# Attention, MLP, embedding gates and mLSTM layers with streamed split weights

A Trainium2 kernel in Tile, and a series of changes to it. Each change is traced through the code, then its result is given.

The kernel streams 138 weight units of 2,048 columns through three `raw` buffers; ScalarE and VectorE split each into `hi` and `lo` parts that TensorE multiplies with split activations into `psa` accumulators. A Python counter, `clock`, advances one slot per 512 weight columns: `open_slot` issues splits ahead of use and loads one unit per four slots, and `close_slot` runs the work that `at` has queued for that slot. Attention, the MLPs, the gates and the mLSTM are interleaved with the weight stream in this way. Row scales come from `rstd_rows`, which hands out its `rb` tile at once and fills it six slots later in `finish`; in `gate` and the `B_XM` stream, `late` holds back the readers until then. SBUF pools open and close per phase, and the build derives the semaphores from the order in which the code reads and writes each tile.

## The kernel

This version passes the check below.

~~~python
from contextlib import ExitStack
import numpy as np
import concourse.bass as bass
import concourse.bacc as bacc
import concourse.tile as tile
from concourse import mybir
from concourse.bass_utils import run_bass_kernel_spmd
F32 = mybir.dt.float32
F32R = mybir.dt.float32r
I32 = mybir.dt.int32
AF = mybir.ActivationFunctionType
ALU = mybir.AluOpType
AX = mybir.AxisListType
PSUM = bass.MemoryType.PSUM
D, S, P = 1024, 256, 128
KT = D // P
FF = 4 * D
NI = 2 * D
H, HD = 16, 64
GROUPS = ((128, 1), (512, 4), (2048, 16))
BH = 4
EPS = 1e-6
BIG = 1e30
RSQRT_MAGIC = 1597463007.0
UC = 2048
HU = 1024
SC = 384
PI = np.array([16 * c + 4 * b + a for a in range(4) for b in range(4) for c in range(16)])
def _blocks(no, ks, first=2):
    os = [tuple(range(first))] + [(o,) for o in range(first, no)]
    return [(b, list(ks)) for b in os]
def _pairs(no, ks):
    return [((o, o + 1), list(ks)) for o in range(0, no, 2)]
def _qkv():
    out = []
    for qt in range(4):
        out += [(qt, ("qk", g)) for g in range(3)] + [(qt, ("v", 0))]
        if qt % 2 == 0:
            out.append((qt, ("v", 2)))
    return out
def _tiles(blocks):
    return [(o, k) for b, ks in blocks for k in ks for o in b]
B_PROJ = _pairs(8, range(2))
B_WOA = _blocks(8, range(6))
B_WOB = _blocks(8, range(6, 8))
B_W1 = _blocks(32, range(8))
B_W2 = _blocks(8, range(32), 1)
B_GATE = _blocks(8, range(8))
B_XM = _blocks(16, range(8))
B_Z = _blocks(4, range(8), 1)
B_WD = (_blocks(8, range(8)), _blocks(8, range(8)))
SEQ = {}
UNITS = []
def _add(name, n):
    SEQ[name] = len(UNITS)
    UNITS.extend([name] * n)
_add("qkv", 36)
_add("proj0", 1)
_add("woA", 3)
_add("woB", 1)
_add("w1_0", 16)
_add("w2_0", 16)
_add("gate0", 4)
_add("xm", 8)
CORE = (("z0", 2), ("z1", 2), ("z2", 2), ("z3", 2), ("wd0", 4), ("proj1", 1), ("wd1", 4))
for _n, _w in CORE:
    _add(_n, _w)
_add("w1_1", 16)
_add("w2_1", 16)
_add("gate1", 4)
NU = len(UNITS)
PCOL = {}
_pc = 0
for _n, _w in (("gA", 8), ("gM0", 8), ("gM1", 8), ("gP0", 8), ("gP1", 8), ("gB", 8), ("qg", 3), ("kg", 3), ("isl", 8),
               ("bg", 8), ("cb", 16), ("hg", 16), ("sk", 16), ("cw", 64), ("wq", 64), ("wk", 64), ("wv", 64)):
    PCOL[_n] = (_pc, _w)
    _pc += _w
NP = _pc
RCOL = {"wkr": (0, 256), "g0": (256, 512), "g1": (768, 512), "g2": (1280, 512)}
NR = 1792
CCOL = {"tri": (0, 128), "mA": (128, 256), "m32": (384, 32)}
NC_ = 416
def _consts():
    c = np.zeros((P, NC_), np.float32)
    i = np.arange(P)
    c[:, 0:128] = i[:, None] <= i[None, :]
    c[:, 128:384] = np.where(np.arange(256)[None, :] < i[:, None], BIG, 0.0)
    c[:, 384:416] = (i[:, None] // 4) == np.arange(32)[None, :]
    nd = np.full((P, 2, SC), -BIG, np.float32)
    for c4 in range(4):
        t4 = PI[c4 * 64:(c4 + 1) * 64]
        dist = t4[:, None] - np.concatenate([PI, t4, t4])[None, :]
        g = np.repeat([0, 2, 1] if c4 % 2 else [0, 1, 2], [256, 64, 64])[None, :]
        win = np.array([w for w, _ in GROUPS])[g]
        dil = np.array([d for _, d in GROUPS])[g]
        ok = (dist >= 0) & (dist <= win) & (dist % dil == 0)
        nd[c4 % 2 * 64:c4 % 2 * 64 + 64, c4 // 2] = np.where(ok, -dist, -BIG)
    return c, nd.reshape(P, 2 * SC), np.eye(P, dtype=np.float32)
def build(tc, a):
    nc = tc.nc
    ctx = ExitStack()
    with ctx:
        _build(ctx, tc, nc, a)
def _build(ctx, tc, nc, a):
    def pool(n, b=1, c=ctx, **k):
        if "space" not in k:
            k["reuse_waits"] = "tile"
        return c.enter_context(tc.tile_pool(name=n, bufs=b, **k))
    base = pool("base")
    rawp, hip, lop = pool("raw", 3), pool("hi", 3 * UC // HU), pool("lo", 3 * UC // HU)
    psa = pool("psa", 3, space=PSUM)
    pst = pool("pst", 2, space=PSUM)
    pss = pool("pss", 2, space=PSUM)
    psm = pool("psm", 1, space=PSUM)
    act = nc.scalar.activation
    dve = nc.vector
    mm = nc.tensor.matmul
    BACK = 100
    raw, hi, lo = {}, {}, {}
    def dma(u):
        if u < NU:
            raw[u] = rawp.tile([P, UC], F32, name="raw")
            nc.sync.dma_start(raw[u], a["w"][u])
    def split(u, c, n=2, back=BACK):
        if u >= NU:
            return
        t = u, c * 512 // HU
        if c * 512 % HU == 0:
            hi[t] = hip.tile([P, HU], F32R, name="hi")
            lo[t] = lop.tile([P, HU], F32R, name="lo")
        s = slice(c * 512, (c + n) * 512)
        d = slice(c * 512 % HU, c * 512 % HU + n * 512)
        with tc.high_priority(offset=-back):
            act(hi[t][:, d], raw[u][:, s], AF.Copy)
            dve.tensor_tensor(lo[t][:, d], raw[u][:, s], hi[t][:, d], op=ALU.subtract)
    def parts(p, name, *shape, **k):
        t = p.tile([P, 2, *shape], F32R, name=name, **k)
        return [t, t[:, 0], t[:, 1]]
    def weights(u, c, w):
        n, c = (u, c // HU), c % HU
        return hi[n][:, c:c + w], lo[n][:, c:c + w]
    WARM = 9
    LQ, LS, LD = 6, 10, 4
    fill = {}
    clock = [0]
    ahead = [6]
    lead = [LQ]
    LV = 6
    LT = 3
    PX = 30
    SA = 2
    SB = 6
    GT, HS, HO = (4, 6, 7), (6, 12, 18, 24), (0, 2, 5, 7)
    ST0 = 3.5
    ST1 = 1
    TQ = 4
    TA = (12, 7)
    def at(slot, f, *args):
        fill.setdefault(slot, []).append((f, args))
    def open_slot():
        u, c = divmod(clock[0], 4)
        while ahead[0] + 2 <= clock[0] + lead[0]:
            ahead[0] += 2
            split(*divmod(ahead[0], 4))
        if c == 0:
            dma(u + LD)
        return u, c
    def close_slot():
        for f, args in fill.pop(clock[0], []):
            f(*args)
        clock[0] += 1
    xctx0 = ExitStack()
    x = pool("x0", c=xctx0, side="right").tile([P, KT, S], F32, name="x")
    prm = base.tile([P, NP], F32, name="prm")
    ident = base.tile([P, P], F32, name="ident")
    ones = base.tile([P, P], F32, name="ones")
    dve.memset(ones, 1.0)
    nc.sync.dma_start(prm, a["prm"])
    for u in range(2):
        raw[u] = rawp.tile([P, UC], F32, name="raw")
        for j in range(4):
            if u == 0:
                nc.sync.dma_start(x[:, 2 * j:2 * j + 2], a["x"][:, 2 * j:2 * j + 2])
            nc.sync.dma_start(raw[u][:, j * 512:(j + 1) * 512], a["w"][u, :, j * 512:(j + 1) * 512])
    nc.sync.dma_start(ident, a["eye"])
    first = base.tile([P, 1], F32, name="first")
    act(first, ones[:, 0:1], AF.Exp)
    warm = psm.tile([P, 512], F32, name="sm")
    for _ in range(WARM):
        mm(warm[:, 0:128], ones, ones, start=True, stop=True)
    def pr(n):
        o, w = PCOL[n]
        return prm[:, o:o + w]
    hA = parts(base, "h", KT, S)
    sqp = pool("sq", 2)
    class Stats:
        def __init__(self):
            self.n = 0
        def add(self, xp):
            t = sqp.tile([P, 512], F32, name="sqa" if self.n == 0 else "sqt", bufs=1)
            act(t, xp.rearrange("p a b -> p (a b)"), AF.Square)
            if self.n == 0:
                self.acc = t
            else:
                dve.tensor_tensor(self.acc, self.acc, t, op=ALU.add)
            self.n += 1
        def total(self):
            self.s = sqp.tile([P, S], F32, name="ssum", bufs=1)
            dve.tensor_tensor(self.s, self.acc[:, 0:256], self.acc[:, 256:512], op=ALU.add)
            self.ps = psm.tile([P, 512], F32, name="sm")
            for b in range(2):
                mm(self.ps[:, 256 + b:257 + b], self.s[:, b * P:(b + 1) * P], ones[:, 0:1], start=True, stop=True)
        def ms_eps(self):
            v = sqp.tile([P, 2], F32, name="v")
            dve.tensor_scalar(v, self.ps[:, 256:258], 1.0 / D, EPS, op0=ALU.mult, op1=ALU.add)
            return v
    def rsqrt(y, v, shape):
        t = sqp.tile(shape, F32, name="rt")
        dve.tensor_scalar(y.bitcast(I32), v.bitcast(I32), -0.5, RSQRT_MAGIC, op0=ALU.mult, op1=ALU.add)
        for _ in range(3):
            dve.tensor_tensor(t, y, y, op=ALU.mult)
            dve.scalar_tensor_tensor(t, t, -0.5, v, op0=ALU.mult, op1=ALU.mult)
            dve.scalar_tensor_tensor(y, t, 1.5, y, op0=ALU.add, op1=ALU.mult)
    def spread(ps, col, out):
        dg = sqp.tile([P, 2, P], F32, name="dg", bufs=1)
        for b in range(2):
            dve.tensor_scalar(dg[:, b], ident, col[:, b:b + 1], None, op0=ALU.mult)
        for b in range(2):
            mm(ps[:, b * P:(b + 1) * P], ones, dg[:, b], start=True, stop=True)
        act(out, ps[:, 0:256], AF.Copy)
    def scaled(h, k, xk, g):
        act(h[1][:, k], xk, AF.Copy, scale=g[:, k:k + 1])
        dve.scalar_tensor_tensor(h[2][:, k], xk, g[:, k:k + 1], h[1][:, k], op0=ALU.mult, op1=ALU.subtract)
    def rstd_rows(st, power):
        rb = sqp.tile([P, S], F32, name="rb")
        def finish():
            v = st.ms_eps()
            r = sqp.tile([P, 2], F32, name="r")
            if power == 2:
                dve.reciprocal(r, v)
            else:
                rsqrt(r, v, [P, 2])
            spread(st.ps, r, rb)
        at(clock[0] + SA, st.total)
        at(clock[0] + SB, finish)
        return rb
    def stream(blocks, h, done):
        i = 0
        for os, ks in blocks:
            accs = [psa.tile([P, 2, S], F32, name="acc") for _ in os]
            for k in ks:
                for q, o in enumerate(os):
                    if i % 4 == 0:
                        u, c = open_slot()
                    wh, wl = weights(u, (i % 16) * P, P)
                    acc, first, last = accs[q], k == ks[0], k == ks[-1]
                    mm(acc.rearrange("p a b -> p (a b)"), wh, h[0][:, :, k], start=first, stop=False, skip_group_check=True)
                    mm(acc[:, 0], wl, h[1][:, k], start=False, stop=last, skip_group_check=True)
                    if last:
                        done(o, acc)
                    if i % 4 == 3:
                        close_slot()
                    i += 1
    def stream_pairs(blocks, h, done):
        i = 0
        for os, ks in blocks:
            acc = psa.tile([P, 2, S], F32, name="acc")
            for k in ks:
                for q, o in enumerate(os):
                    if i % 4 == 0:
                        u, c = open_slot()
                    wh, wl = weights(u, (i % 16) * P, P)
                    first, last = k == ks[0] and q == 0, k == ks[-1]
                    mm(acc[:, q], wh, h[1][:, k], start=first, stop=False, skip_group_check=True)
                    mm(acc[:, q], wh, h[2][:, k], start=False, stop=False, skip_group_check=True)
                    mm(acc[:, q], wl, h[1][:, k], start=False, stop=last, skip_group_check=True)
                    if last and q == 1:
                        done(os, acc)
                    if i % 4 == 3:
                        close_slot()
                    i += 1
    def late(t0, f, *args):
        if clock[0] > t0 + SB:
            f(*args)
        else:
            at(t0 + SB, f, *args)
    def whole(out, acc):
        act(out, acc[:, 1], AF.Copy)
        dve.tensor_tensor(out, out, acc[:, 0], op=ALU.add)
    actx = ExitStack()
    atp = pool("attn", c=actx)
    nd = atp.tile([P, 2, SC], F32, name="nd")
    nc.sync.dma_start(nd, a["nd"].rearrange("p (b n) -> p b n", b=2))
    dma(2)
    dma(3)
    st = Stats()
    for j in range(4):
        for k in (2 * j, 2 * j + 1):
            scaled(hA, k, x[:, k], pr("gA"))
        split(0, j, 1, 0)
    for j in range(4):
        split(1, j, 1, 0)
    for j in range(4):
        st.add(x[:, 2 * j:2 * j + 2])
    hW = [atp.tile([P, KT, P], F32R, name=f"hW{n}") for n in "hl"]
    epsx = atp.tile([P, 2], F32, name="epsx")
    rx = atp.tile([P, 4], F32, name="rx")
    kg = atp.tile([P, 3], F32, name="kg")
    kgain = atp.tile([P, 3, 8], F32, name="kgain")
    dve.scalar_tensor_tensor(kg, pr("qg"), HD ** -0.5, pr("kg"), op0=ALU.mult, op1=ALU.mult)
    for g in range(3):
        dve.tensor_scalar(kgain[:, g], pr("isl"), kg[:, g:g + 1], None, op0=ALU.mult)
    def first_stats():
        st.total()
        sw = atp.tile([P, P], F32, name="sw")
        dve.tensor_copy(sw[:, 0:64], st.s[:, 192:256])
        dve.tensor_copy(sw[:, 64:128], st.s[:, 0:64])
        for n, t in ((2, st.s[:, 64:192]), (3, sw)):
            mm(st.ps[:, 256 + n:257 + n], t, ones[:, 0:1], start=True, stop=True)
        v = atp.tile([P, 4], F32, name="v4")
        dve.tensor_scalar(v, st.ps[:, 256:260], 1.0 / D, EPS, op0=ALU.mult, op1=ALU.add)
        dve.tensor_scalar(epsx, v[:, 0:2], EPS, None, op0=ALU.mult)
        rsqrt(rx, v, [P, 4])
    def wrap():
        for n in range(2):
            act(hW[n][:, :, 0:64], hA[n + 1][:, :, 192:256], AF.Copy)
            act(hW[n][:, :, 64:128], hA[n + 1][:, :, 0:64], AF.Copy)
    at(0, first_stats)
    at(8, wrap)
    pj = base.tile([P, KT, S], F32, name="pj")
    rep = pj.rearrange("p a b -> p (a b)")[:, 0:NR]
    mcomp = base.tile([P, 16, 4], F32, name="mcomp")
    wgX = base.tile([P, 16, 8], F32, name="wgX")
    wgM = base.tile([P, 16, 8], F32, name="wgM")
    def small_products():
        nc.sync.dma_start(rep, a["rep"])
        wq, wk, wv = (pr(n).rearrange("p (k j) -> p k j", j=4) for n in ("wq", "wk", "wv"))
        t2 = atp.tile([P, 16, 8], F32, name="t2")
        def contract(out, w, name, n, add=None):
            o, c = RCOL[name]
            r = rep[:, o:o + c].rearrange("p (k n j) -> p k n j", n=n, j=4)
            t = atp.tile([P, 16, 8, 4], F32, name="ct")[:, :, :n]
            for k in range(0, 16, 8):
                nc.gpsimd.tensor_tensor(t[:, k:k + 8], w[:, k:k + 8, None, :].to_broadcast([P, 8, n, 4]),
                                        r[:, k:k + 8], op=ALU.mult)
            for j in range(2):
                nc.gpsimd.tensor_tensor(t[:, :, :, j], t[:, :, :, j], t[:, :, :, j + 2], op=ALU.add)
            nc.gpsimd.tensor_tensor(out, t[:, :, :, 0], t[:, :, :, 1], op=ALU.add)
            if add is not None:
                nc.gpsimd.tensor_tensor(add, add, out, op=ALU.add)
        for n, c in enumerate(((mcomp, wq, "wkr", 4), (wgX, wq, "g0", 8), (t2, wk, "g1", 8, wgX), (wgM, wv, "g2", 8))):
            at(clock[0] + 4 * n + 1, contract, *c)
    at(44, small_products)
    oT = parts(atp, "oT", KT, S)
    QT, KTt, VT = {}, {}, {}
    STAT = {}
    def qk_stats(b, acc):
        sq = atp.tile([P, 8, HD], F32, name="sqh")
        act(sq, acc.rearrange("p (h d) -> p h d", d=HD), AF.Square)
        if b == 0:
            STAT["ss"] = atp.tile([P, 2, 8], F32, name="ss", bufs=2)
        dve.tensor_reduce(STAT["ss"][:, b], sq, axis=AX.X, op=ALU.add)
    def qk_norm(accs):
        v = atp.tile([P, 2, 8], F32, name="vqk", bufs=2)
        dve.scalar_tensor_tensor(v, STAT["ss"], 1.0 / HD, epsx[:, :, None].to_broadcast([P, 2, 8]), op0=ALU.mult, op1=ALU.add)
        f = atp.tile([P, 2, 8], F32, name="fqk", bufs=2)
        rsqrt(f, v, [P, 2, 8])
        n = atp.tile([P, 2, 512], F32, name="nqk")
        for b in range(2):
            dve.tensor_tensor(n[:, b].rearrange("p (h d) -> p h d", d=HD), accs[b].rearrange("p (h d) -> p h d", d=HD),
                              f[:, b, :, None].to_broadcast([P, 8, HD]), op=ALU.mult)
        return n
    def qk_turn(qt, g, ty, n):
        ps = pst.tile([P, 2, S], F32, name="tp")
        for pair in range(2):
            for b in range(2):
                nc.tensor.transpose(ps[:, pair, b * P:(b + 1) * P], n[:, b, ty * 256 + pair * P:ty * 256 + (pair + 1) * P], ident)
        t = [atp.tile([P, 2, S], F32R if g == 0 else F32, name=f"t{ty}{g}{n}", bufs=2) for n in ("hl" if g == 0 else "h")]
        if ty == 0:
            act(t[0], ps, AF.Copy)
            if g == 0:
                dve.tensor_tensor(t[1], ps, t[0], op=ALU.subtract)
        else:
            for pair in range(2):
                c = 2 * qt + pair
                act(t[0][:, pair], ps[:, pair], AF.Copy, scale=kgain[:, g, c:c + 1])
                if g == 0:
                    dve.scalar_tensor_tensor(t[1][:, pair], ps[:, pair], kgain[:, g, c:c + 1], t[0][:, pair],
                                             op0=ALU.mult, op1=ALU.subtract)
        (QT if ty == 0 else KTt)[qt, g] = t
    def v_tile(qt, g):
        n, c = (0, 2) if g == 0 else (1, 4)
        if (qt, n) not in VT:
            VT[qt, n] = atp.tile([P, c, 256], F32, name=f"v{n}", bufs=1 + n)
        return VT[qt, n]
    def v_out(qt, g, b, acc):
        vt = v_tile(qt, g)
        if g == 0:
            act(vt[:, b], acc, AF.Copy, scale=rx[:, b:b + 1])
            return
        c = 2 * b + (g == 2)
        n = b + 2 * (g == 2)
        for r, c4 in ((slice(0, 64), c), (slice(64, 128), (c + 1) % 4)):
            act(vt[r, c4], acc[r], AF.Copy, scale=rx[r, n:n + 1])
    def qkv_block(qt, what, g):
        u0 = clock[0] // 4
        accs = []
        for i in range(8):
            open_slot()
            for j in (2 * i, 2 * i + 1):
                b, k = divmod(j, 8)
                if k == 0:
                    pl, nm = (pss, "sc") if qt == 0 and g == 0 and what == "qk" and b == 0 else (psa, "acc")
                    accs.append(pl.tile([P, 512], F32, name=nm))
                wh, wl = weights(u0 + k // 4, k % 4 * 512, 512)
                if (what, g) == ("v", 2):
                    hh, hl = (t[:, k] for t in hW) if b else (t[:, k, 64:192] for t in hA[1:])
                else:
                    hh, hl = (t[:, k, b * P:(b + 1) * P] for t in hA[1:])
                mm(accs[b], hh, wh, start=(k == 0), stop=False)
                mm(accs[b], hh, wl, start=False, stop=False)
                mm(accs[b], hl, wh, start=False, stop=(k == 7))
                if k == 7:
                    if what == "qk":
                        qk_stats(b, accs[b])
                    elif g == 0:
                        v_out(qt, 0, b, accs[b][:, 0:256])
                        v_out(qt, 1, b, accs[b][:, 256:512])
                    else:
                        v_out(qt, 2, b, accs[b][:, 0:256])
                        v_out(qt + 1, 2, b, accs[b][:, 256:512])
            if i == 7 and what == "qk":
                n = qk_norm(accs)
                for ty in range(2):
                    at(clock[0] + TQ + ty, qk_turn, qt, g, ty, n)
            close_slot()
    INST = {}
    def scores(qt, i):
        pair, b = divmod(i, 2)
        tb = slice(b * P, (b + 1) * P)
        (qh, ql), (kh, kl) = QT[qt, 0], KTt[qt, 0]
        two = [(slice(r * HD, r * HD + HD), pss.tile([P, 512], F32, name="sc")[:, 0:SC]) for r in range(2)]
        for q, k, first, last in ((qh, kh, True, False), (qh, kl, False, False), (ql, kh, False, True)):
            for r, ps in two:
                mm(ps[:, 0:256], q[r, pair, tb], k[r, pair], start=first, stop=last)
        for n in range(2):
            for e in range(2):
                t4 = slice(b * P + 64 * e, b * P + 64 * e + 64)
                g = 1 + (n + e) % 2
                for r, ps in two:
                    mm(ps[64 * e:64 * e + 64, 256 + 64 * n:320 + 64 * n], QT[qt, g][0][r, pair, t4], KTt[qt, g][0][r, pair, t4],
                       start=True, stop=True)
        for r in range(2):
            j, ps = 2 * pair + r, two[r][1]
            sc = atp.tile([P, SC], F32, name="scs", bufs=2)
            m = atp.tile([P, 4], F32, name="m", bufs=8)
            slope = float(np.float32(2.0 ** (-8.0 * (4 * qt + j + 1) / H)))
            dve.tensor_tensor_reduce(sc, ps, nd[:, b], slope, -3e38, ALU.add, ALU.max, m[:, 0:1])
            dve.tensor_scalar(m[:, 1:2], m[:, 0:1], -1.0, None, op0=ALU.mult)
            act(sc, sc, AF.Exp, bias=m[:, 1:2], accum_out=m[:, 2:3])
            INST[qt, 2 * j + b] = (sc, m)
    def turn(qt, i):
        pe, m = INST[qt, i]
        dve.reciprocal(m[:, 3:4], m[:, 2:3])
        dve.tensor_scalar(pe, pe, m[:, 3:4], None, op0=ALU.mult)
        ps = pst.tile([P, 2, S], F32, name="tp")
        psf = ps.rearrange("p a b -> p (a b)")[:, 0:SC]
        for k in range(3):
            nc.tensor.transpose(psf[:, k * P:(k + 1) * P], pe[:, k * P:(k + 1) * P], ident)
        pt = atp.tile([P, SC], F32, name="pt", bufs=4)
        act(pt, psf, AF.Copy)
        INST[qt, i] = pt
    OS = {}
    def values(qt, i):
        pair, b = divmod(i, 2)
        if i == 0:
            OS[qt] = psm.tile([P, 2, S], F32, name="sm")
        two = []
        for r in range(2):
            j = 2 * pair + r
            two.append((OS[qt][r * HD:r * HD + HD, pair, b * P:(b + 1) * P], slice(j * HD, (j + 1) * HD), INST.pop((qt, 2 * j + b))))
        for n in range(2):
            for out, cols, pt in two:
                mm(out, VT[qt, 0][:, n, cols], pt[:, n * P:(n + 1) * P], start=(n == 0), stop=False, skip_group_check=True)
        for e in range(2):
            c = slice(64 * e, 64 * e + 64)
            for out, cols, pt in two:
                mm(out[:, c], VT[qt, 1][:, 2 * b + e, cols], pt[:, 256 + 64 * e:320 + 64 * e], start=False, stop=True,
                   skip_group_check=True)
    def heads_done(qt):
        k = slice(2 * qt, 2 * qt + 2)
        act(oT[1][:, k], OS[qt], AF.Copy)
        dve.tensor_tensor(oT[2][:, k], OS[qt], oT[1][:, k], op=ALU.subtract)
    def attend(qt, t0, step):
        for i in range(4):
            at(t0 + int((2 * i + 1) * step) + LV, values, qt, i)
        for i in range(4):
            for r in range(2):
                at(t0 + int((2 * i + r) * step) + LT, turn, qt, 4 * (i // 2) + 2 * r + i % 2)
        for i in range(4):
            at(t0 + int(2 * i * step), scores, qt, i)
        at(t0 + int(7 * step) + LV + 1, heads_done, qt)
    for qt, (what, g) in _qkv():
        if (what, g) == ("v", 0):
            attend(qt, clock[0] + TA[qt % 2], ST0 if qt < 3 else ST1)
        qkv_block(qt, what, g)
    lead[0] = LS
    def proj(layer, p, tags):
        ptile = p.tile([P, 2, S], F32, name="pT", tag=tags[0])
        nc.sync.dma_start(ptile, a["p"][layer])
        ph = parts(p, "pTp", 2, S, tag=tags[1])
        def prep():
            act(ph[1], ptile, AF.Copy)
            dve.tensor_tensor(ph[2], ptile, ph[1], op=ALU.subtract)
        return prep, ph
    prep, ph = proj(0, atp, ("sqh", "nqk"))
    prep()
    def span(os):
        return slice(os[0], os[-1] + 1)
    def proj_done(os, acc):
        act(pj[:, span(os)], acc, AF.Copy)
    stream_pairs(B_PROJ, ph, proj_done)
    def add_x(o, acc):
        with tc.high_priority(offset=PX):
            for n in range(2):
                dve.tensor_tensor(x[:, o], x[:, o], acc[:, n], op=ALU.add)
    stream(B_WOA, oT, add_x)
    def next_h(k, h, g, stats, xx):
        scaled(h, k, xx[:, k], pr(g))
        if k % 2:
            stats.add(xx[:, k - 1:k + 1])
    mst = Stats()
    def wob_done(o, acc):
        add_x(o, acc)
        next_h(o, hA, "gM0", mst, x)
    stream(B_WOB, oT, wob_done)
    actx.close()
    def mlp(layer, xx, h1, mst, hid, tmp, h2, g2, gst):
        half = {}
        def mid(o, acc):
            if o % 2 == 0:
                half["u"] = tmp.tile([P, 2, S], F32, name="u", bufs=2)
            u = half["u"]
            whole(u[:, o % 2], acc)
            if o % 2:
                s = tmp.tile([P, 2, S], F32, name="s", bufs=2)
                dve.scalar_tensor_tensor(s, u, 0.0, u, op0=ALU.max, op1=ALU.mult)
                act(hid[1][:, o - 1:o + 1], s, AF.Copy)
                dve.tensor_tensor(hid[2][:, o - 1:o + 1], s, hid[1][:, o - 1:o + 1], op=ALU.subtract)
        r2 = rstd_rows(mst, 2)
        stream(B_W1, h1, mid)
        def fin(o, acc):
            t = tmp.tile([P, 2, S], F32, name="u", bufs=2)[:, 0]
            whole(t, acc)
            dve.tensor_tensor(t, t, r2, op=ALU.mult)
            dve.tensor_tensor(xx[:, o], xx[:, o], t, op=ALU.add)
            next_h(o, h2, g2, gst, xx)
        stream(B_W2, hid, fin)
    def gate(layer, h2, gst, tmp, finish):
        rb = rstd_rows(gst, 1)
        def rest(o, t):
            dve.tensor_tensor(t, t, rb, op=ALU.mult)
            g = tmp.tile([P, 2, S], F32, name="s", bufs=2)[:, 0]
            act(g, t, AF.Sigmoid)
            dve.tensor_tensor(t, g, pj[:, o], op=ALU.mult)
            finish(o, t)
        t0 = clock[0]
        def done(o, acc):
            t = tmp.tile([P, S], F32, name="gt", bufs=3)
            whole(t, acc)
            late(t0, rest, o, t)
        stream(B_GATE, h2, done)
    mctx = ExitStack()
    mp = pool("mlp0", c=mctx)
    hid = parts(mp, "hid", 32, S)
    hgp = pool("hG", c=xctx0, side="right")
    hG = parts(hgp, "hG", KT, S)
    gst = Stats()
    mlp(0, x, hA, mst, hid, mp, hG, "gP0", gst)
    mctx.close()
    xp1 = pool("x1")
    xn = xp1.tile([P, KT, S], F32, name="xn")
    hB = parts(xp1, "hB", KT, S)
    mctx = ExitStack()
    mp = pool("gate0", c=mctx)
    ust = Stats()
    def finish0(o, t):
        dve.tensor_tensor(xn[:, o].rearrange("p (c b a) -> p a b c", c=16, b=4, a=4),
                          x[:, o].rearrange("p (a b c) -> p a b c", a=4, b=4, c=16),
                          t.rearrange("p (a b c) -> p a b c", a=4, b=4, c=16), op=ALU.add)
        next_h(o, hA, "gB", ust, xn)
    gate(0, hG, gst, mp, finish0)
    mctx.close()
    xctx0.close()
    x = xn
    lctx = ExitStack()
    lp = pool("lstm", c=lctx)
    cst = lp.tile([P, NC_], F32, name="cst")
    nc.sync.dma_start(cst, a["cst"])
    def cs(n):
        o, w = CCOL[n]
        return cst[:, o:o + w]
    xc = lp.tile([P, 16, S], F32, name="xc")
    V = lp.tile([P, 2, 16, 136], F32, name="V")
    SM = [lp.tile([P, 400], F32, name=f"S{h}") for h in range(4)]
    xctx = ExitStack()
    xp_ = pool("lstm_x", c=xctx)
    cw = pr("cw").rearrange("p (k w) -> p k w", w=4)
    wvc = pr("wv").rearrange("p (k j) -> p k j", j=4)
    m32 = cs("m32")
    urb = [rstd_rows(ust, 1)]
    U = {}
    def block_diag(k):
        bm = xp_.tile([P, P], F32, name="bm", bufs=4)
        bv = xp_.tile([P, 136], F32, name="bv", bufs=4)
        for t, w in ((bm, mcomp), (bv, wvc)):
            nc.gpsimd.tensor_tensor(t[:, 0:128].rearrange("p (n j) -> p n j", j=4),
                                    m32[:, :, None].to_broadcast([P, 32, 4]),
                                    w[:, k, None, :].to_broadcast([P, 32, 4]), op=ALU.mult)
        nc.gpsimd.tensor_copy(bv[:, 128:136], wgM[:, k])
        return bm, bv
    def v_proj(k, xm, bv):
        ps = pst.tile([P, 2, S], F32, name="tp")
        for b in range(2):
            mm(ps[:, b, 0:136], xm[:, k % 2, b * P:(b + 1) * P], bv, start=True, stop=True)
        act(V[:, :, k], ps[:, :, 0:136], AF.Copy)
    def u_proj(j, bms):
        h, kk = divmod(2 * j, 4)
        if kk == 0:
            U[h] = xp_.tile([P, 4, 264], F32, name="ut", bufs=2)
            nc.gpsimd.tensor_copy(U[h][:, :, 256:264], wgX[:, 4 * h:4 * h + 4])
        ps = pst.tile([P, 2, S], F32, name="tp")
        for i in range(2):
            mm(ps[:, i], bms[i], xc[:, 2 * j + i], start=True, stop=True)
        act(U[h][:, kk:kk + 2, 0:256], ps, AF.Copy)
    gacc = lp.tile([P, 2, 8], F32, name="gacc")
    def s_mat(h):
        ps = pss.tile([P, 512], F32, name="sc")
        for k in range(4):
            mm(ps[:, 0:264], xc[:, 4 * h + k, 0:128], U[h][:, k, :], start=(k == 0), stop=(k == 3))
        for k in range(4):
            mm(ps[:, 264:400], xc[:, 4 * h + k, 128:256], U[h][:, k, 128:264], start=(k == 0), stop=(k == 3))
        act(SM[h], ps[:, 0:400], AF.Copy)
        with tc.high_priority(offset=-200):
            for k in range(4 * h, 4 * h + 4):
                act(xc[:, k], xc[:, k], AF.Copy, scale=pr("sk")[:, k:k + 1])
        for b, c in ((0, 256), (1, 392)):
            dve.tensor_tensor(gacc[:, b], SM[h][:, c:c + 8], pr("bg") if h == 0 else gacc[:, b], op=ALU.add)
    XM = {}
    xm0 = clock[0]
    def xm_done(o, acc):
        j = o // 2
        if o % 2 == 0:
            XM[j] = xp_.tile([P, 2, S], F32, name="xm", bufs=3)
        xm = XM[j]
        whole(xm[:, o % 2], acc)
        if o % 2 == 0:
            return
        late(xm0, xm_rest, o - 1, xm)
    def xm_rest(o, xm):
        j = o // 2
        dve.tensor_tensor(xm, xm, urb[0][:, None, :].to_broadcast([P, 2, S]), op=ALU.mult)
        y = xp_.tile([P, 2, S], F32, name="y", bufs=2)
        for i in range(2):
            act(y[:, i], xm[:, i], AF.Identity, scale=cw[:, o + i, 3:4], bias=pr("cb")[:, o + i:o + i + 1])
        for s in range(1, 4):
            for i in range(2):
                dve.scalar_tensor_tensor(y[:, i, s:], xm[:, i, :S - s], cw[:, o + i, 3 - s:4 - s], y[:, i, s:],
                                         op0=ALU.mult, op1=ALU.add)
        act(xc[:, o:o + 2], y, AF.Silu)
        bds = [block_diag(o + i) for i in range(2)]
        t = clock[0]
        at(t + 2, v_proj, o, xm, bds[0][1])
        at(t + 2, v_proj, o + 1, xm, bds[1][1])
        at(t + 4, u_proj, j, [b[0] for b in bds])
        if j % 2:
            at(t + 6, s_mat, j // 2)
    stream(B_XM, hA, xm_done)
    gates = lp.tile([P, 2, 8], F32, name="gates")
    ai = lp.tile([P, 2, 4], F32, name="ai")
    em = lp.tile([P, 2, 4], F32, name="em")
    Mrow = lp.tile([4, S], F32, name="Mrow")
    gt = lambda n: lp.tile([P, 2, 4], F32, name=n)
    SMALL = {}
    def gates_a():
        vg = lp.tile([P, 2, 8], F32, name="vg")
        dve.tensor_reduce(vg, V[:, :, :, 128:136].rearrange("p b k g -> p b g k"), axis=AX.X, op=ALU.add)
        dve.tensor_tensor(gates, gacc, vg, op=ALU.add)
        f = gates[:, :, 4:8]
        af = gt("af")
        dve.scalar_tensor_tensor(af, f, -1.0, f, op0=ALU.mult, op1=ALU.max)
        e = gt("e")
        act(e, af, AF.Exp, scale=-1.0)
        d, z, z2, p, lf = (gt(n) for n in ("d", "zz", "z2", "pp", "lf"))
        dve.tensor_scalar(d, e, 2.0, None, op0=ALU.add)
        dve.reciprocal(d, d)
        dve.tensor_tensor(z, e, d, op=ALU.mult)
        dve.tensor_tensor(z2, z, z, op=ALU.mult)
        dve.tensor_scalar(p, z2, 1.0 / 15, None, op0=ALU.mult)
        for c in (13, 11, 9, 7, 5, 3):
            dve.scalar_tensor_tensor(p, p, 1.0 / c, z2, op0=ALU.add, op1=ALU.mult)
        dve.scalar_tensor_tensor(p, p, 1.0, z, op0=ALU.add, op1=ALU.mult)
        dve.tensor_scalar(lf, f, 0.0, None, op0=ALU.min)
        dve.scalar_tensor_tensor(lf, p, -2.0, lf, op0=ALU.mult, op1=ALU.add)
        SMALL["lf"] = lf
    def gates_b():
        lf = SMALL["lf"]
        ps = psm.tile([P, 512], F32, name="sm")
        mm(ps[:, 0:4], cs("tri"), lf[:, 0], start=True, stop=True)
        mm(ps[:, 4:8], ones, lf[:, 0], start=True, stop=False)
        mm(ps[:, 4:8], cs("tri"), lf[:, 1], start=False, stop=True)
        bs = gt("bs")
        dve.tensor_copy(bs.rearrange("p b h -> p (b h)"), ps[:, 0:8])
        dve.tensor_tensor(ai, gates[:, :, 0:4], bs, op=ALU.subtract)
        SMALL["bs"], SMALL["ps"] = bs, ps
    def gates_c():
        ps = SMALL["ps"]
        for b in range(2):
            nc.tensor.transpose(ps[0:4, 16 + b * P:16 + (b + 1) * P], ai[:, b], ident)
        arow = lp.tile([4, S], F32, name="arow")
        dve.tensor_copy(arow, ps[0:4, 16:16 + S])
        dve.tensor_tensor_scan(Mrow, arow, arow, -3e38, ALU.max, ALU.max)
    def gates_d():
        ps = SMALL["ps"]
        for b in range(2):
            nc.tensor.transpose(ps[:, 300 + 4 * b:304 + 4 * b], Mrow[:, b * P:(b + 1) * P], ident[0:4, 0:4])
        mt = gt("mt")
        dve.tensor_tensor(mt.rearrange("p b h -> p (b h)"), ps[:, 300:308],
                          SMALL["bs"].rearrange("p b h -> p (b h)"), op=ALU.add)
        act(em, mt, AF.Exp, scale=-1.0)
    at(clock[0] + 6, gates_a)
    SZ, HEAD = {}, {}
    zp = None
    def decay(h):
        ps = pst.tile([P, 2, S], F32, name="tp")
        mm(ps[:, 0], ident[0:4, h:h + 1].to_broadcast([4, P]), Mrow, start=True, stop=True)
        w = zp.tile([P, 384], F32, name="w", bufs=2)
        mA = cs("mA")
        dve.tensor_tensor(w[:, 0:256], ps[:, 0], mA, op=ALU.add)
        dve.tensor_tensor(w[:, 256:384], ps[:, 0, 128:256], mA[:, 0:128], op=ALU.add)
        act(w[:, 0:256], w[:, 0:256], AF.Exp, scale=-1.0, bias=ai[:, 0, h:h + 1])
        act(w[:, 256:384], w[:, 256:384], AF.Exp, scale=-1.0, bias=ai[:, 1, h:h + 1])
        p = zp.tile([P, 384], F32, name="p", bufs=2)
        c = (NI // BH) ** -0.5
        dve.scalar_tensor_tensor(p[:, 0:256], SM[h][:, 0:256], c, w[:, 0:256], op0=ALU.mult, op1=ALU.mult)
        dve.scalar_tensor_tensor(p[:, 256:384], SM[h][:, 264:392], c, w[:, 256:384], op0=ALU.mult, op1=ALU.mult)
        HEAD[h] = {"p": p}
    def memory(h):
        p = HEAD[h]["p"]
        sm = psm.tile([P, 512], F32, name="sm")
        mm(sm[:, 256:257], p[:, 0:128], ones[:, 0:1], start=True, stop=True)
        mm(sm[:, 257:258], p[:, 128:256], ones[:, 0:1], start=True, stop=False)
        mm(sm[:, 257:258], p[:, 256:384], ones[:, 0:1], start=False, stop=True)
        nums = []
        sq = zp.tile([P, 2, 512], F32, name="nsq")
        ss = None
        for j in range(2):
            ps = pss.tile([P, 512], F32, name="sc")
            for i in range(2):
                k = 4 * h + 2 * j + i
                mm(ps[:, i * S:(i + 1) * S], V[:, 0, k, 0:128], p[:, 0:256], start=True, stop=False)
                mm(ps[:, i * S + 128:(i + 1) * S], V[:, 1, k, 0:128], p[:, 256:384], start=False, stop=True)
            nums.append(ps)
            t = sq[:, j]
            act(t, ps, AF.Square)
            if j == 0:
                ss = t
            else:
                dve.tensor_tensor(ss, ss, t, op=ALU.add)
        s1 = zp.tile([P, S], F32, name="s1")
        dve.tensor_tensor(s1, ss[:, 0:256], ss[:, 256:512], op=ALU.add)
        HEAD[h].update(sm=sm, nums=nums, s1=s1)
    def factor(h):
        sm, s1 = HEAD[h]["sm"], HEAD[h]["s1"]
        for b in range(2):
            mm(sm[:, 258 + b:259 + b], s1[:, b * P:(b + 1) * P], ones[:, 0:1], start=True, stop=True)
        dd, v, f = (zp.tile([P, 2], F32, name=n) for n in ("dd", "vv", "ff"))
        dve.scalar_tensor_tensor(dd, sm[:, 256:258], -1.0, em[:, :, h], op0=ALU.mult, op1=ALU.max)
        dve.tensor_tensor(dd, sm[:, 256:258], dd, op=ALU.max)
        dve.scalar_tensor_tensor(dd, dd, EPS, dd, op0=ALU.mult, op1=ALU.mult)
        dve.scalar_tensor_tensor(v, sm[:, 258:260], BH / NI, dd, op0=ALU.mult, op1=ALU.add)
        rsqrt(f, v, [P, 2])
        fb = zp.tile([P, S], F32, name="fb")
        spread(sm, f, fb)
        HEAD[h]["fb"] = fb
    def merge(h):
        fb, nums = HEAD[h]["fb"], HEAD[h]["nums"]
        o = [t[:, h % 2 * 4:h % 2 * 4 + 4] for t in (hA if h > 1 else hB)[1:]]
        for j in range(2):
            t = zp.tile([P, 2, S], F32, name="mt", bufs=2)
            for i in range(2):
                k = 4 * h + 2 * j + i
                act(t[:, i], nums[j][:, i * S:(i + 1) * S], AF.Copy, scale=pr("hg")[:, k:k + 1])
            dve.tensor_tensor(t, t, fb[:, None, :].to_broadcast([P, 2, S]), op=ALU.mult)
            dve.tensor_tensor(t, t, xc[:, 4 * h + 2 * j:4 * h + 2 * j + 2], op=ALU.add)
            dve.tensor_tensor(t, t, SZ[h][:, 2 * j:2 * j + 2], op=ALU.mult)
            act(o[0][:, 2 * j:2 * j + 2], t, AF.Copy)
            dve.tensor_tensor(o[1][:, 2 * j:2 * j + 2], t, o[0][:, 2 * j:2 * j + 2], op=ALU.subtract)
    def z_units(h, pool_):
        sz = SZ[h] = pool_.tile([P, 4, S], F32, name="sz", bufs=2 if h else 1)
        def done(o, acc):
            if o % 2 == 0:
                SZ["t"] = pool_.tile([P, 2, S], F32, name="zt", bufs=1)
            t = SZ["t"]
            whole(t[:, o % 2], acc)
            if o % 2:
                dve.tensor_tensor(t, t, urb[0][:, None, :].to_broadcast([P, 2, S]), op=ALU.mult)
                act(sz[:, o - 1:o + 1], t, AF.Silu)
        stream(B_Z, hA, done)
    mst = Stats()
    def down(n):
        def done(o, acc):
            add_x(o, acc)
            if n == 1:
                next_h(o, hB, "gM1", mst, x)
        stream(B_WD[n], hA if n else hB, done)
    def close_x():
        nonlocal zp
        xctx.close()
        zp = pool("lstm_z", c=lctx)
    for part, _ in CORE:
        if part == "z0":
            z_units(0, lp)
            while fill:
                for f, args in fill.pop(min(fill)):
                    f(*args)
            close_x()
            t = clock[0]
            for n, f in zip(GT, (gates_b, gates_c, gates_d)):
                at(t + n, f)
            for h in range(4):
                for n, f in zip(HO, (decay, memory, factor, merge)):
                    at(t + HS[h] + n, f, h)
        elif part[0] == "z":
            z_units(int(part[1]), zp)
        elif part == "proj1":
            prep, ph = proj(1, zp, ("zt", "nsq"))
            prep()
            stream_pairs(B_PROJ, ph, proj_done)
        else:
            down(int(part[2]))
    lctx.close()
    mctx = ExitStack()
    mp = pool("mlp1", c=mctx)
    hid = parts(mp, "hid", 32, S)
    gst = Stats()
    mlp(1, x, hB, mst, hid, mp, hA, "gP1", gst)
    def finish1(o, t):
        dve.tensor_tensor(t, x[:, o], t, op=ALU.add)
        nc.sync.dma_start(a["out"][:, o], t)
    gate(1, hA, gst, mp, finish1)
    mctx.close()
    assert not fill, fill
def _pack(w, tiles):
    t = [w[k * P:(k + 1) * P, o * P:(o + 1) * P] for o, k in tiles]
    t = np.stack(t, 1).reshape(P, -1, UC)
    return [t[:, i] for i in range(t.shape[1])]
def _feat(v):
    return np.ascontiguousarray(v.reshape(-1, P).T)
def _layout(i):
    qkv = i["a_w_qkv"][0].reshape(KT, P, 3, 3, 4, 256)
    units = []
    for qt, (what, g) in _qkv():
        if what == "qk":
            two = (g, 0, qt), (g, 1, qt)
        else:
            two = ((0, 2, qt), (1, 2, qt)) if g == 0 else ((2, 2, qt), (2, 2, qt + 1))
        w = np.concatenate([qkv[:, :, g, ty, q] for g, ty, q in two], 2)
        for k in (0, 4):
            units.append(w[k:k + 4].transpose(1, 0, 2).reshape(P, UC))
    wo = i["a_w_o"][0]
    up, down = i["b_w_up"][0], i["b_w_down"][0]
    for name in dict.fromkeys(UNITS[36:]):
        if name[:4] == "proj":
            w, t = i["ple_w_proj"][int(name[4])], B_PROJ
        elif name == "woA":
            w, t = wo, B_WOA
        elif name == "woB":
            w, t = wo, B_WOB
        elif name[:2] == "w1":
            w, t = i["mlp_w1"][int(name[3])], B_W1
        elif name[:2] == "w2":
            w, t = i["mlp_w2"][int(name[3])], B_W2
        elif name[:4] == "gate":
            w, t = i["ple_w_gate"][int(name[4])], B_GATE
        elif name == "xm":
            w, t = up[:, :NI], B_XM
        elif name[0] == "z":
            h = int(name[1])
            w, t = up[:, NI + h * 512:NI + (h + 1) * 512], B_Z
        else:
            n = int(name[2])
            w, t = down[n * 1024:(n + 1) * 1024], B_WD[n]
        units += _pack(w, _tiles(t))
    w = np.stack(units)
    assert w.shape == (NU, P, UC)
    x = i["x"][0].T.reshape(KT, P, S).transpose(1, 0, 2)
    p = i["p"][:, 0].transpose(0, 2, 1).reshape(2, 2, P, S).transpose(0, 2, 1, 3)
    p = np.stack([p[0][..., PI], p[1]])
    def blk(v):
        return v[0].reshape(16, P, 4).transpose(1, 0, 2).reshape(P, 64)
    n = np.arange(P) // 4
    wk = i["b_w_k"][0].reshape(16, 32, 4, 4)
    wg = i["b_w_gate"][0].reshape(3, 16, 32, 4, 8)
    par = {
        "gA": _feat(i["a_norm"][0]), "gB": _feat(i["b_norm"][0]),
        "gM0": _feat(i["mlp_norm"][0]), "gM1": _feat(i["mlp_norm"][1]),
        "gP0": _feat(i["ple_norm"][0]), "gP1": _feat(i["ple_norm"][1]),
        "qg": np.tile(i["a_q_gain"][0].T, (2, 1)), "kg": np.tile(i["a_k_gain"][0].T, (2, 1)),
        "isl": 2.0 ** ((2 * np.arange(8)[None] + np.arange(P)[:, None] // HD + 1) * 8.0 / H),
        "bg": np.tile(i["b_b_gate"][0][None], (P, 1)),
        "cb": _feat(i["b_conv_b"][0]), "hg": _feat(i["b_h_gain"][0]), "sk": _feat(i["b_skip"][0]),
        "cw": i["b_conv_w"][0].T.reshape(16, P, 4).transpose(1, 0, 2).reshape(P, 64),
        "wq": blk(i["b_w_q"]), "wk": blk(i["b_w_k"]), "wv": blk(i["b_w_v"]),
    }
    prm = np.concatenate([par[k].astype(np.float32) for k in PCOL], 1)
    rep = np.concatenate(
        [wk[:, n].transpose(1, 0, 2, 3).reshape(P, 256)]
        + [wg[m][:, n].transpose(1, 0, 3, 2).reshape(P, 512) for m in range(3)], 1)
    cst, nd, eye = _consts()
    return {k: np.ascontiguousarray(v, dtype=np.float32) for k, v in {
        "w": w, "x": x[:, :, PI], "p": p, "prm": prm, "rep": rep, "cst": cst, "nd": nd, "eye": eye}.items()}
def kernel(**inputs):
    arrays = _layout({k: np.asarray(v) for k, v in inputs.items()})
    nc = bacc.Bacc("TRN2", target_bir_lowering=False, num_devices=1)
    aps = {k: nc.dram_tensor(k, v.shape, F32, kind="ExternalInput").ap() for k, v in arrays.items()}
    aps["out"] = nc.dram_tensor("out", (P, KT, S), F32, kind="ExternalOutput").ap()
    with tile.TileContext(nc) as tc:
        build(tc, aps)
    r = run_bass_kernel_spmd(nc, [arrays], core_ids=[0])
    o = np.asarray(r.results[0]["out"])
    return np.ascontiguousarray(o.transpose(2, 1, 0).reshape(1, S, D))
~~~

## The check

Each version is built for the chip and then run in the instruction-level simulator with its race detector on. The run must end, and the outputs must be finite and agree with the reference within bounds. A version can fail by a data race (a PSUM bank conflict among them), a semaphore race, a deadlock, NaN or inf, wrong values, a read of memory that it has not written, or a refusal by the build. The simulator fills memory that was never written with NaN and refuses most reads of bytes that still belong to an earlier tile. Tile gives a tile its slot at its first write; tiles of one tag take their slots in the order in which the code first writes them, while other ready work may be reordered; a deadlock over slots is found when the kernel is built.

## Change 1, to the kernel above

~~~diff
--- before.py
+++ after.py
@@ -761,7 +761,7 @@
                 mm(ps[:, i * S:(i + 1) * S], V[:, 0, k, 0:128], p[:, 0:256], start=True, stop=False)
                 mm(ps[:, i * S + 128:(i + 1) * S], V[:, 1, k, 0:128], p[:, 256:384], start=False, stop=True)
             nums.append(ps)
-            t = sq[:, j]
+            t = zp.tile([P, 512], F32, name=f"nsq{j}")
             act(t, ps, AF.Square)
             if j == 0:
                 ss = t
@@ -834,7 +834,7 @@
         elif part[0] == "z":
             z_units(int(part[1]), zp)
         elif part == "proj1":
-            prep, ph = proj(1, zp, ("zt", "nsq"))
+            prep, ph = proj(1, zp, ("nsq0", "pTp"))
             prep()
             stream_pairs(B_PROJ, ph, proj_done)
         else:
~~~

The change gives the squares in `memory` two tiles, `nsq0` and `nsq1`, and moves the second `proj` call to the tags `nsq0` and `pTp`. Two things are to be checked: whether the `lstm_z` pool fits in SBUF with these tags and the `sq` tile still declared, and whether `ptile` takes the `nsq0` slot only after the last read by `memory(3)`.

`close_x()` opens `lstm_z` while these pools are open, in bytes per partition: `base` 28,416, `raw`, `hi` and `lo` 24,576 each, `sq` 8,448, `x1` 24,576, `lstm` 50,592. Together they hold 185,760. The Trainium skill's page "SBUF — State Buffer" gives about 208 KiB usable, so about 27,000 bytes remain.

The earlier tags of `lstm_z` take 26,720: `w` and `p` 3,072 each, `nsq` 4,096, `s1` and `fb` 1,024 each, `mt` 4,096, `sz` 8,192, `zt` 2,048, and 96 for `dd`, `vv`, `ff`. `nsq0` and `nsq1` add 2,048 each, and `pTp`, which no longer shares `nsq`, adds 4,096. The sum is 34,912. Even with the unwritten `sq` left out of the count it is 30,816.

`memory(3)` is queued 24 + 2 = 26 slots after `z0`; `z1` to `z3` and `wd0` fill 40 slots before `proj`. The last reads of `nsq0` therefore stand ahead of the load of `ptile`, which waits for them. That order is right, but `lstm_z` cannot be placed and the build stops there.

Verdict: the build refuses it.

Result: the version was refused by the build.

~~~text
ValueError: Not enough space for pool "lstm_z" with 34.09375 kb per partition, max_allocated=0 in MemoryType.SB. There was 26.4375 kb per partition left
  Pool allocated at kernel.py:108
  line 929, in kernel: build(tc, aps)
  line 102, in build: with ctx:
~~~

## Change 2, to the kernel above

~~~diff
--- before.py
+++ after.py
@@ -647,7 +647,6 @@
         for b, c in ((0, 256), (1, 392)):
             dve.tensor_tensor(gacc[:, b], SM[h][:, c:c + 8], pr("bg") if h == 0 else gacc[:, b], op=ALU.add)
     XM = {}
-    xm0 = clock[0]
     def xm_done(o, acc):
         j = o // 2
         if o % 2 == 0:
@@ -656,9 +655,7 @@
         whole(xm[:, o % 2], acc)
         if o % 2 == 0:
             return
-        late(xm0, xm_rest, o - 1, xm)
-    def xm_rest(o, xm):
-        j = o // 2
+        o -= 1
         dve.tensor_tensor(xm, xm, urb[0][:, None, :].to_broadcast([P, 2, S]), op=ALU.mult)
         y = xp_.tile([P, 2, S], F32, name="y", bufs=2)
         for i in range(2):
~~~

The change removes the deferral through `late` and runs the body of `xm_rest` directly inside `xm_done`. Two things are to be checked: whether `finish` in `rstd_rows` has written `urb[0]` before the first `xm_done` that multiplies by it, and whether `o` and `j` in the merged body name the same channels and `XM` tile as they did in `xm_rest`.

Let the `B_XM` stream start at slot t. `urb = [rstd_rows(ust, 1)]` is traced at the same clock, so `finish` is queued with `at(clock[0] + SB, finish)` for the close of slot t+6. The first block holds outputs 0 and 1 and sixteen weight tiles, four per slot. Output 1 ends at `i` = 15, so `done(o, acc)` runs in slot t+3, and the merged body multiplies `xm` by `urb[0]` there. In code order this read stands three slots before the only write of the tile, `act(out, ps[:, 0:256], AF.Copy)` in `spread`. No dependence can make it wait for a later write.

The tag `rb` has two slots. `r2` of the first `mlp` and `rb` of the first `gate` came before, so this third tile falls on the bytes of `r2`, which the simulator refuses to read; a chip would scale by a stale row.

In the merged body `j` is taken from the odd `o`; for `o` = 1 it is 0, and `o -= 1` gives 0, as in `xm_rest`. The indices hold. The first multiplication breaks the version.

Verdict: it reads memory that it has not written, or goes out of bounds.

Result: the version read memory that it had not written, or went out of bounds.

~~~text
RuntimeError: Attempt to read data for sbuf tensor rb_5114 (id: 748) accessed memory that's potentially conflicting with
  - rb_3184 (line 235, 
~~~

## Change 3, to the kernel above

~~~diff
--- before.py
+++ after.py
@@ -23,7 +23,7 @@
 BIG = 1e30
 RSQRT_MAGIC = 1597463007.0
 UC = 2048
-HU = 1024
+HU = 512
 SC = 384
 PI = np.array([16 * c + 4 * b + a for a in range(4) for b in range(4) for c in range(16)])
 def _blocks(no, ks, first=2):
@@ -115,35 +115,36 @@
     act = nc.scalar.activation
     dve = nc.vector
     mm = nc.tensor.matmul
-    BACK = 100
     raw, hi, lo = {}, {}, {}
     def dma(u):
         if u < NU:
             raw[u] = rawp.tile([P, UC], F32, name="raw")
             nc.sync.dma_start(raw[u], a["w"][u])
-    def split(u, c, n=2, back=BACK):
+    def split(u, c, back=None):
         if u >= NU:
             return
-        t = u, c * 512 // HU
+        n = u, c * 512 // HU
         if c * 512 % HU == 0:
-            hi[t] = hip.tile([P, HU], F32R, name="hi")
-            lo[t] = lop.tile([P, HU], F32R, name="lo")
-        s = slice(c * 512, (c + n) * 512)
-        d = slice(c * 512 % HU, c * 512 % HU + n * 512)
-        with tc.high_priority(offset=-back):
-            act(hi[t][:, d], raw[u][:, s], AF.Copy)
-            dve.tensor_tensor(lo[t][:, d], raw[u][:, s], hi[t][:, d], op=ALU.subtract)
+            hi[n] = hip.tile([P, HU], F32R, name="hi")
+            lo[n] = lop.tile([P, HU], F32R, name="lo")
+        s = slice(c * 512, c * 512 + 512)
+        d = slice(c * 512 % HU, c * 512 % HU + 512)
+        with tc.high_priority(offset=-(BACK if back is None else back)):
+            act(hi[n][:, d], raw[u][:, s], AF.Copy)
+            dve.tensor_tensor(lo[n][:, d], raw[u][:, s], hi[n][:, d], op=ALU.subtract)
     def parts(p, name, *shape, **k):
         t = p.tile([P, 2, *shape], F32R, name=name, **k)
         return [t, t[:, 0], t[:, 1]]
     def weights(u, c, w):
         n, c = (u, c // HU), c % HU
         return hi[n][:, c:c + w], lo[n][:, c:c + w]
+    CH = 512
     WARM = 9
-    LQ, LS, LD = 6, 10, 4
+    BACK = 100
+    LQ, LS, LD = 7, 11, 4
     fill = {}
     clock = [0]
-    ahead = [6]
+    ahead = [7]
     lead = [LQ]
     LV = 6
     LT = 3
@@ -159,8 +160,8 @@
         fill.setdefault(slot, []).append((f, args))
     def open_slot():
         u, c = divmod(clock[0], 4)
-        while ahead[0] + 2 <= clock[0] + lead[0]:
-            ahead[0] += 2
+        while ahead[0] < clock[0] + lead[0]:
+            ahead[0] += 1
             split(*divmod(ahead[0], 4))
         if c == 0:
             dma(u + LD)
@@ -297,9 +298,9 @@
     for j in range(4):
         for k in (2 * j, 2 * j + 1):
             scaled(hA, k, x[:, k], pr("gA"))
-        split(0, j, 1, 0)
+        split(0, j, 0)
     for j in range(4):
-        split(1, j, 1, 0)
+        split(1, j, 0)
     for j in range(4):
         st.add(x[:, 2 * j:2 * j + 2])
     hW = [atp.tile([P, KT, P], F32R, name=f"hW{n}") for n in "hl"]
~~~

The change halves the `hi` and `lo` tiles to 512 columns and splits weights one chunk at a time, with leads of 7 and 11. Two things are to be checked: whether every `raw` tile is fully split in code order before `dma(u + LD)` needs its slot, and whether twelve `hi` and `lo` slots hold all live chunks while `qkv_block` reads its two units twice.

`rawp` has three slots, so `dma(u + LD)` with `LD` 4 takes the slot of `raw[u + 1]`. It is called at slot 4u, after the `while` loop. With lead 7 the loop has reached chunk 4u+7, the last of unit u+1; with lead 11 it has reached 4u+11, the last of unit u+2. All four splits stand before the load. The opening `dma(3)` precedes `split(0, j, 0)` in the code, but those splits need `raw[0]` and free `hi` and `lo` slots, never `raw[3]`, so the load waits without a circle.

Chunk n takes the slot of chunk n−12. In a `qkv_block` that starts at slot 8m, chunk 8m+k is last read in slot 8m+4+k//2. Slot 8m+i writes chunk 8m+i+7 over 8m+i−5. For i up to 4 that chunk belongs to the previous block; for i = 5, 6, 7 it was last read in slots 8m+4, 8m+4 and 8m+5.

In `stream`, slot c reads chunk c alone and writes c+11 over c−1. At the switch, slot 144 writes 151 to 155 over 139 to 143, last read by slot 143. Twelve slots suffice.

Verdict: it passes the check.

Result: the version passed the check.

## Change 4, on top of change 3

~~~diff
--- before.py
+++ after.py
@@ -762,7 +762,7 @@
                 mm(ps[:, i * S:(i + 1) * S], V[:, 0, k, 0:128], p[:, 0:256], start=True, stop=False)
                 mm(ps[:, i * S + 128:(i + 1) * S], V[:, 1, k, 0:128], p[:, 256:384], start=False, stop=True)
             nums.append(ps)
-            t = sq[:, j]
+            t = zp.tile([P, 512], F32, name=f"nsq{j}")
             act(t, ps, AF.Square)
             if j == 0:
                 ss = t
@@ -835,7 +835,7 @@
         elif part[0] == "z":
             z_units(int(part[1]), zp)
         elif part == "proj1":
-            prep, ph = proj(1, zp, ("zt", "nsq"))
+            prep, ph = proj(1, zp, ("nsq0", "pTp"))
             prep()
             stream_pairs(B_PROJ, ph, proj_done)
         else:
~~~

The change replaces the halves of `sq` in `memory` by tiles `nsq0` and `nsq1`, and the second `proj` call uses the tags `nsq0` and `pTp`. Two things are to be checked: whether the `nsq0` slot is free of reads from `memory(3)` when `ptile` is loaded, and whether `lstm_z` has room for `pTp`, both new tags and the remaining `nsq` declaration.

The last users of `nsq0` in `memory(3)` are the sum `dve.tensor_tensor(ss, ss, t, op=ALU.add)` and the line that forms `s1`. `memory(3)` is queued at `HS[3]` + `HO[1]` = 26 slots after `z0`, while `z1`, `z2`, `z3` (24 slots) and `wd0` (16 slots) all precede `proj`. Those reads stand earlier in the code, `nsq0` has one slot, and the load of `ptile`, also 2,048 bytes, waits for its release. This place holds.

Twelve `hi` and twelve `lo` slots of 2,048 bytes still make 24,576 per pool. With `raw` 24,576, `base` 28,416, `sq` 8,448, `x1` 24,576 and `lstm` 50,592, the pools open at `close_x()` hold 185,760 bytes per partition. The Trainium skill's page "SBUF — State Buffer" leaves about 212,992 usable, hence about 27,000 for `lstm_z`.

That pool held 26,720, with `nsq` at 4,096 and `pTp` inside it. Now `nsq0` and `nsq1` add 2,048 each, and `pTp` adds 4,096 under its own tag: 34,912 bytes, or 30,816 without counting the unused `sq`. Both exceed what is left, so the pool cannot be allocated.

Verdict: the build refuses it.

Result: the version was refused by the build.

~~~text
ValueError: Not enough space for pool "lstm_z" with 34.09375 kb per partition, max_allocated=0 in MemoryType.SB. There was 26.4375 kb per partition left
  Pool allocated at kernel.py:108
  line 930, in kernel: build(tc, aps)
  line 102, in build: with ctx:
~~~

## Change 5, on top of change 3

~~~diff
--- before.py
+++ after.py
@@ -648,7 +648,6 @@
         for b, c in ((0, 256), (1, 392)):
             dve.tensor_tensor(gacc[:, b], SM[h][:, c:c + 8], pr("bg") if h == 0 else gacc[:, b], op=ALU.add)
     XM = {}
-    xm0 = clock[0]
     def xm_done(o, acc):
         j = o // 2
         if o % 2 == 0:
@@ -657,9 +656,7 @@
         whole(xm[:, o % 2], acc)
         if o % 2 == 0:
             return
-        late(xm0, xm_rest, o - 1, xm)
-    def xm_rest(o, xm):
-        j = o // 2
+        o -= 1
         dve.tensor_tensor(xm, xm, urb[0][:, None, :].to_broadcast([P, 2, S]), op=ALU.mult)
         y = xp_.tile([P, 2, S], F32, name="y", bufs=2)
         for i in range(2):
~~~

The change folds `xm_rest` into `xm_done`, so that the scaling, convolution and scheduling follow each odd output at once instead of passing through `late`. Two things are to be checked: whether `j` and the decremented `o` still select the right `XM` tile and parameter columns, and whether `urb[0]` is written by `finish` in `rstd_rows` ahead of every read of it in `xm_done`.

For an odd output, `j = o // 2` is evaluated before `o -= 1`. Output 1 gives `j` 0 and then `o` 0; output 3 gives 1 and 2. `XM[j]` is thus the tile that the even output created, and `cw[:, o + i, 3:4]` starts at the even channel, as `late` passed `o - 1` before. The indices hold.

`rstd_rows(ust, 1)` is called at slot t, the start of the `B_XM` stream. It queues `st.total` for the close of t+2 and `finish` for the close of t+6; only `spread` inside `finish` writes the row tile. The first block covers outputs 0 and 1 with sixteen tiles in four slots, so `xm_done` for output 1 runs in slot t+3 and reads `urb[0]` there. The read precedes the write in code order, and nothing makes it wait for that write.

Under tag `rb`, with two slots, this is the third tile after `r2` of the first `mlp` and `rb` of the first `gate`. The bytes it meets still belong to `r2`, and the simulator refuses the read. A chip would multiply by the wrong row.

Verdict: it reads memory that it has not written, or goes out of bounds.

Result: the version read memory that it had not written, or went out of bounds.

~~~text
RuntimeError: Attempt to read data for sbuf tensor rb_5746 (id: 1068) accessed memory that's potentially conflicting with
  - rb_3528 (line 236, 
~~~

## Change 6, to the kernel above

This one passes the check and is taken as given; later changes start from it.

~~~diff
--- before.py
+++ after.py
@@ -244,7 +244,7 @@
         at(clock[0] + SA, st.total)
         at(clock[0] + SB, finish)
         return rb
-    def stream(blocks, h, done):
+    def stream(blocks, h, done, defer=0):
         i = 0
         for os, ks in blocks:
             accs = [psa.tile([P, 2, S], F32, name="acc") for _ in os]
@@ -257,7 +257,10 @@
                     mm(acc.rearrange("p a b -> p (a b)"), wh, h[0][:, :, k], start=first, stop=False, skip_group_check=True)
                     mm(acc[:, 0], wl, h[1][:, k], start=False, stop=last, skip_group_check=True)
                     if last:
-                        done(o, acc)
+                        if defer and i < 16:
+                            at(clock[0] + defer, done, o, acc)
+                        else:
+                            done(o, acc)
                     if i % 4 == 3:
                         close_slot()
                     i += 1
~~~

## Change 7, on top of change 6

~~~diff
--- before.py
+++ after.py
@@ -150,6 +150,7 @@
     PX = 30
     SA = 2
     SB = 6
+    DF = 3
     GT, HS, HO = (4, 6, 7), (6, 12, 18, 24), (0, 2, 5, 7)
     ST0 = 3.5
     ST1 = 1
@@ -282,11 +283,6 @@
                     if i % 4 == 3:
                         close_slot()
                     i += 1
-    def late(t0, f, *args):
-        if clock[0] > t0 + SB:
-            f(*args)
-        else:
-            at(t0 + SB, f, *args)
     def whole(out, acc):
         act(out, acc[:, 1], AF.Copy)
         dve.tensor_tensor(out, out, acc[:, 0], op=ALU.add)
@@ -561,18 +557,15 @@
         stream(B_W2, hid, fin)
     def gate(layer, h2, gst, tmp, finish):
         rb = rstd_rows(gst, 1)
-        def rest(o, t):
+        def done(o, acc):
+            t = tmp.tile([P, 2, S], F32, name="u", bufs=2)[:, 0]
+            whole(t, acc)
             dve.tensor_tensor(t, t, rb, op=ALU.mult)
             g = tmp.tile([P, 2, S], F32, name="s", bufs=2)[:, 0]
             act(g, t, AF.Sigmoid)
             dve.tensor_tensor(t, g, pj[:, o], op=ALU.mult)
             finish(o, t)
-        t0 = clock[0]
-        def done(o, acc):
-            t = tmp.tile([P, S], F32, name="gt", bufs=3)
-            whole(t, acc)
-            late(t0, rest, o, t)
-        stream(B_GATE, h2, done)
+        stream(B_GATE, h2, done, DF)
     mctx = ExitStack()
     mp = pool("mlp0", c=mctx)
     hid = parts(mp, "hid", 32, S)
@@ -650,7 +643,6 @@
         for b, c in ((0, 256), (1, 392)):
             dve.tensor_tensor(gacc[:, b], SM[h][:, c:c + 8], pr("bg") if h == 0 else gacc[:, b], op=ALU.add)
     XM = {}
-    xm0 = clock[0]
     def xm_done(o, acc):
         j = o // 2
         if o % 2 == 0:
@@ -659,9 +651,7 @@
         whole(xm[:, o % 2], acc)
         if o % 2 == 0:
             return
-        late(xm0, xm_rest, o - 1, xm)
-    def xm_rest(o, xm):
-        j = o // 2
+        o -= 1
         dve.tensor_tensor(xm, xm, urb[0][:, None, :].to_broadcast([P, 2, S]), op=ALU.mult)
         y = xp_.tile([P, 2, S], F32, name="y", bufs=2)
         for i in range(2):
@@ -678,7 +668,7 @@
         at(t + 4, u_proj, j, [b[0] for b in bds])
         if j % 2:
             at(t + 6, s_mat, j // 2)
-    stream(B_XM, hA, xm_done)
+    stream(B_XM, hA, xm_done, DF)
     gates = lp.tile([P, 2, 8], F32, name="gates")
     ai = lp.tile([P, 2, 4], F32, name="ai")
     em = lp.tile([P, 2, 4], F32, name="em")
~~~

The change removes `late`, merges `rest` and `xm_rest` into their callbacks, and passes `DF` to `stream` for `B_GATE` and `B_XM`. Two things are to be checked: whether `finish` in `rstd_rows` writes its row tile before every callback, deferred or not, that reads it as `rb` or `urb[0]`, and whether three `acc` slots in `psa` suffice while the deferred callbacks wait.

In `gate`, `rstd_rows(gst, 1)` at slot t0 queues `finish` for the close of t0+6. `B_GATE` opens with outputs 0 and 1: sixteen tiles, ending at `i` = 14 and 15 in slot t0+3. Their callbacks are queued for t0+3+`DF` = t0+6, behind `finish` in the same list, so they read a written `rb`. Output 2 takes `i` = 16 to 23 and ends in slot t0+5. There `i < 16` is false, `done` runs at once, and `dve.tensor_tensor(t, t, rb, op=ALU.mult)` reads `rb` one slot before `finish` writes it. In the first `gate` this is only the second tile of tag `rb`, which has two slots, so its bytes have never been written.

For `B_XM` the same deferral puts output 1 behind `finish` at slot t+6; output 2 returns before the multiplication, and output 3 ends at t+7. `urb[0]` is safe.

In `psa`, outputs 0 and 1 hold two of three slots. `whole` reads the third in slot t0+5, before output 3 starts in t0+6, and the two held ones need nothing of output 3. The slots suffice; the early read of `rb` decides.

Verdict: it reads memory that it has not written, or goes out of bounds.

Result: the version read memory that it had not written, or went out of bounds.

~~~text
RuntimeError: Attempt to read data for sbuf tensor rb_4804 (id: 695) accessed memory that's uninitialized
~~~

## Change 8, on top of change 6

~~~diff
--- before.py
+++ after.py
@@ -150,6 +150,7 @@
     PX = 30
     SA = 2
     SB = 6
+    DF = 3
     GT, HS, HO = (4, 6, 7), (6, 12, 18, 24), (0, 2, 5, 7)
     ST0 = 3.5
     ST1 = 1
@@ -282,11 +283,6 @@
                     if i % 4 == 3:
                         close_slot()
                     i += 1
-    def late(t0, f, *args):
-        if clock[0] > t0 + SB:
-            f(*args)
-        else:
-            at(t0 + SB, f, *args)
     def whole(out, acc):
         act(out, acc[:, 1], AF.Copy)
         dve.tensor_tensor(out, out, acc[:, 0], op=ALU.add)
@@ -561,18 +557,15 @@
         stream(B_W2, hid, fin)
     def gate(layer, h2, gst, tmp, finish):
         rb = rstd_rows(gst, 1)
-        def rest(o, t):
+        def done(o, acc):
+            t = tmp.tile([P, 2, S], F32, name="u", bufs=2)[:, 0]
+            whole(t, acc)
             dve.tensor_tensor(t, t, rb, op=ALU.mult)
             g = tmp.tile([P, 2, S], F32, name="s", bufs=2)[:, 0]
             act(g, t, AF.Sigmoid)
             dve.tensor_tensor(t, g, pj[:, o], op=ALU.mult)
             finish(o, t)
-        t0 = clock[0]
-        def done(o, acc):
-            t = tmp.tile([P, S], F32, name="gt", bufs=3)
-            whole(t, acc)
-            late(t0, rest, o, t)
-        stream(B_GATE, h2, done)
+        stream(B_GATE, h2, done, DF)
     mctx = ExitStack()
     mp = pool("mlp0", c=mctx)
     hid = parts(mp, "hid", 32, S)
@@ -650,7 +643,6 @@
         for b, c in ((0, 256), (1, 392)):
             dve.tensor_tensor(gacc[:, b], SM[h][:, c:c + 8], pr("bg") if h == 0 else gacc[:, b], op=ALU.add)
     XM = {}
-    xm0 = clock[0]
     def xm_done(o, acc):
         j = o // 2
         if o % 2 == 0:
@@ -659,9 +651,7 @@
         whole(xm[:, o % 2], acc)
         if o % 2 == 0:
             return
-        late(xm0, xm_rest, o - 1, xm)
-    def xm_rest(o, xm):
-        j = o // 2
+        o -= 1
         dve.tensor_tensor(xm, xm, urb[0][:, None, :].to_broadcast([P, 2, S]), op=ALU.mult)
         y = xp_.tile([P, 2, S], F32, name="y", bufs=2)
         for i in range(2):
@@ -764,7 +754,7 @@
                 mm(ps[:, i * S:(i + 1) * S], V[:, 0, k, 0:128], p[:, 0:256], start=True, stop=False)
                 mm(ps[:, i * S + 128:(i + 1) * S], V[:, 1, k, 0:128], p[:, 256:384], start=False, stop=True)
             nums.append(ps)
-            t = sq[:, j]
+            t = zp.tile([P, 512], F32, name=f"nsq{j}")
             act(t, ps, AF.Square)
             if j == 0:
                 ss = t
@@ -837,7 +827,7 @@
         elif part[0] == "z":
             z_units(int(part[1]), zp)
         elif part == "proj1":
-            prep, ph = proj(1, zp, ("zt", "nsq"))
+            prep, ph = proj(1, zp, ("nsq0", "pTp"))
             prep()
             stream_pairs(B_PROJ, ph, proj_done)
         else:
~~~

The change removes `late`, defers early `gate` outputs by `DF`, runs `xm_done` undeferred, and splits `nsq` into `nsq0` and `nsq1` with new `proj` tags. Two things are to be checked: whether `rb` is written before each `done` in `gate`, deferred or not, that reads it, and whether `urb[0]` is written before the first `xm_done` that multiplies by it.

In `gate`, `finish` is queued for the close of slot t0+6. Outputs 0 and 1 end in t0+3 and are deferred by `DF` = 3 to the same list, behind `finish`. Output 2 ends at `i` = 23 in t0+5, where `i < 16` is false, so `done` reads `rb` before it is written. `stream(B_XM, hA, xm_done)` passes no `DF`: output 1 ends at `i` = 15 in slot t+3 and reads `urb[0]`, which `finish` writes at t+6. Both orders are faulty, but they are met only when the program runs, and the build comes first.

At `close_x()` the open pools hold `base` 28,416, `raw`, `hi` and `lo` 73,728 together, `sq` 8,448, `x1` 24,576 and `lstm` 50,592 bytes per partition: 185,760. Of the roughly 212,992 that the Trainium skill's page "SBUF — State Buffer" leaves usable, about 27,000 remain. `lstm_z` took 26,720; `nsq0`, `nsq1` and a separate `pTp` add 2,048, 2,048 and 4,096. The 34,912 bytes, or 30,816 without the unwritten `sq`, do not fit, and the build refuses the pool.

Verdict: the build refuses it.

Result: the version was refused by the build.

~~~text
ValueError: Not enough space for pool "lstm_z" with 34.09375 kb per partition, max_allocated=0 in MemoryType.SB. There was 26.4375 kb per partition left
  Pool allocated at kernel.py:108
  line 922, in kernel: build(tc, aps)
  line 102, in build: with ctx:
~~~
